# A change to a kernel

A Trainium2 kernel in raw Bass. Each change is traced through the code before it is run; then its result is given, and at the end why.

## The inputs

From the reference program:

~~~python
D_MODEL = 1024
BATCH = 1
SEQ = 512
DEPTH = 2
N_MIXERS = 2
ROPE_THETA = 500000.0
RMS_EPS = 1e-6
Q_BLOCK = 128
MLA_HEADS = 16
MLA_NOPE = 128
MLA_ROPE = 64
MLA_V = 128
MLA_QK = MLA_NOPE + MLA_ROPE
MLA_Q_LORA = 384
MLA_KV_LORA = 256
MLA_IN = MLA_Q_LORA + MLA_KV_LORA + MLA_ROPE + MLA_HEADS * MLA_V
NSA_HEADS = 16
NSA_GROUPS = 4
NSA_HPG = NSA_HEADS // NSA_GROUPS
NSA_DK = 96
NSA_DV = 64
NSA_ROT = NSA_DK // 4
CMP_LEN = 32
CMP_STRIDE = 16
SEL_LEN = 64
N_SELECT = 16
WINDOW = 512
NSA_Q_BLOCK = 64
SEL_FORCE = 1e4
NSA_SIZES = (NSA_HEADS * NSA_DK,
             NSA_GROUPS * NSA_DK, NSA_GROUPS * NSA_DV,
             NSA_GROUPS * NSA_DK, NSA_GROUPS * NSA_DV,
             NSA_GROUPS * NSA_DK, NSA_GROUPS * NSA_DV,
             3 * NSA_HEADS, NSA_HEADS * NSA_DV)
NSA_IN = sum(NSA_SIZES)
kernel_name = "hybrid_mla_nsa_gated_trunk"
_drawn_inputs = setup_inputs
def setup_inputs(seed: int = 0) -> dict:
    key = jax.random.key(seed)
    k = jax.random.split(key, 24)
    n_mla = (DEPTH + N_MIXERS - 1) // N_MIXERS
    n_nsa = (DEPTH + N_MIXERS - 2) // N_MIXERS
    def dense(kk, shape):
        return jax.random.normal(kk, shape, jnp.float32) * shape[-2] ** -0.5
    def gain(kk, shape):
        return 1.0 + 0.05 * jax.random.normal(kk, shape, jnp.float32)
    x = jax.random.normal(k[0], (BATCH, SEQ, D_MODEL), jnp.float32)
    offsets = jax.random.randint(k[1], (BATCH, 1), 0, 1024, dtype=jnp.int32)
    positions = offsets + jnp.arange(SEQ, dtype=jnp.int32)[None, :]
    return {
        "x": x,
        "positions": positions,
        "norm_g": gain(k[2], (DEPTH, D_MODEL)),
        "mla_w_in": dense(k[3], (n_mla, D_MODEL, MLA_IN)),
        "mla_g_cq": gain(k[4], (n_mla, MLA_Q_LORA)),
        "mla_w_uq": dense(k[5], (n_mla, MLA_Q_LORA, MLA_HEADS * MLA_QK)),
        "mla_g_ckv": gain(k[6], (n_mla, MLA_KV_LORA)),
        "mla_w_ukv": dense(k[7], (n_mla, MLA_KV_LORA, MLA_HEADS * (MLA_NOPE + MLA_V))),
        "mla_g_q": gain(k[8], (n_mla, MLA_QK)),
        "mla_g_k": gain(k[9], (n_mla, MLA_QK)),
        "mla_w_out": dense(k[10], (n_mla, MLA_HEADS * MLA_V, D_MODEL)),
        "nsa_w_in": dense(k[11], (n_nsa, D_MODEL, NSA_IN)),
        "nsa_g_q": gain(k[12], (n_nsa, NSA_DK)),
        "nsa_g_k": gain(k[13], (n_nsa, 3, NSA_DK)),
        "nsa_pe_k": 0.02 * jax.random.normal(k[14], (n_nsa, CMP_LEN, NSA_DK), jnp.float32),
        "nsa_w1_k": dense(k[15], (n_nsa, CMP_LEN * NSA_DK, NSA_DK)),
        "nsa_w2_k": dense(k[16], (n_nsa, NSA_DK, NSA_DK)),
        "nsa_pe_v": 0.02 * jax.random.normal(k[17], (n_nsa, CMP_LEN, NSA_DV), jnp.float32),
        "nsa_w1_v": dense(k[18], (n_nsa, CMP_LEN * NSA_DV, NSA_DV)),
        "nsa_w2_v": dense(k[19], (n_nsa, NSA_DV, NSA_DV)),
        "nsa_w_out": dense(k[20], (n_nsa, NSA_HEADS * NSA_DV, D_MODEL)),
    }
def setup_inputs(seed=0):
    import zlib
    import numpy as np
    out = dict(_drawn_inputs(seed))
    spreads = {}
    factors = {'norm_g': 3.798,
     'mla_g_cq': 8.0,
     'mla_g_ckv': 7.961,
     'mla_g_q': 8.0,
     'mla_g_k': 8.0,
     'nsa_g_q': 8.0,
     'nsa_g_k': 8.0,
     'nsa_pe_k': 8.0,
     'nsa_pe_v': 64.0}
    for name, (base, spread) in spreads.items():
        noise = np.random.default_rng([zlib.crc32(name.encode()), seed]).standard_normal(out[name].shape)
        drawn = base * np.exp(spread * noise) if base else spread * noise
        out[name] = __import__('jax').numpy.asarray(drawn.astype(out[name].dtype))
    for name, factor in factors.items():
        out[name] = (out[name] * factor).astype(out[name].dtype)
    return out
~~~

## The kernel

This version passes the check below. Parts that the changes do not touch are left out, as marked.

~~~python
from contextlib import ExitStack
import numpy as np
import concourse.bass as bass
from concourse import mybir
F32 = mybir.dt.float32
F32R = mybir.dt.float32r
BF16 = mybir.dt.bfloat16
I32 = mybir.dt.int32
ACT = mybir.ActivationFunctionType
ALU = mybir.AluOpType
AX = mybir.AxisListType
P = 128
SEQ, DM = 512, 1024
NT = SEQ // P
EPS = 1e-6
# ... lines 16 to 18 left out
H = 16
NOPE, ROPE, DV0 = 128, 64, 128
QK = NOPE + ROPE
HQK = QK // 2
# ... lines 23 to 25 left out
ZZ = H * DV0
HALF0 = ROPE // 2
WQ, WKV = QK, NOPE + DV0
G, HPG, DK, DV = 4, 4, 96, 64
ROT = DK // 4
HALF1 = ROT // 2
LCMP, STRIDE = 32, 16
NCMP = (SEQ - LCMP) // STRIDE + 1
NC = 32
QW = H * DK
KVW = 3 * G * (DK + DV)
KC, VC, KS, VS, KW, VW = 0, 384, 640, 1024, 1280, 1664
GW = 3 * H
Z1 = H * DV
FREQS = HALF0 + HALF1
KP = 4
CW = 512
# ... lines 43 to 49 left out
        self.eng, self.sem, self.n, self.base = eng, sem, 0, 0
    def link(self, ins):
        ins.then_inc(self.sem, 1)
        self.n += 1
        self.eng.wait_ge(self.sem, self.base + self.n)
# ... lines 55 to 60 left out
def mm3(nc, out, a, b, start, stop):
    nc.tensor.matmul(out, a[0], b[0], start=start, stop=False)
    nc.tensor.matmul(out, a[0], b[1], start=False, stop=False)
    return nc.tensor.matmul(out, a[1], b[0], start=False, stop=stop)
def trunk(nc, x, positions, inv_freq, norm_g, mla_w_in, mla_g_cq, mla_w_uq, mla_g_ckv, mla_w_ukv,
          mla_g_q, mla_g_k, mla_w_out, nsa_w_in, nsa_g_q, nsa_g_k, nsa_pe_k, nsa_w1_k, nsa_w2_k,
          nsa_pe_v, nsa_w1_v, nsa_w2_v, nsa_w_out, out):
    with ExitStack() as whole:
        names = set()
        def sem(name):
            assert name not in names
            names.add(name)
            return whole.enter_context(nc.semaphore(name))
        def sb(ctx, name, shape, dt=F32):
            return ctx.enter_context(nc.sbuf_tensor(name, shape, dt))
        keep = lambda name, shape, dt=F32: sb(whole, name, shape, dt)
        whole.enter_context(nc.allow_non_contiguous_dma(reason="gains and positions are short"))
        bank = [whole.enter_context(nc.psum_tensor(f"bank{b}", [P, 512], F32)) for b in range(8)]
        x_sb = keep("x_sb", [P, NT, DM])
        ident = keep("ident", [P, P])
        identb = keep("identb", [P, P], BF16)
# ... lines 82 to 84 left out
        minus_half = keep("minus_half", [P, 16])
        tcos = keep("tcos", [P, NT + 1, FREQS])
        tsin = keep("tsin", [P, NT + 1, FREQS])
# ... lines 88 to 91 left out
        gq1 = keep("gq1", [P, DK])
        gk1 = keep("gk1", [P, 3, DK])
        w_raw = [keep(f"w_raw{s}", [P, KP, CW]) for s in range(2)]
        w_landed = [sem(f"w_landed{s}") for s in range(2)]
        w_hi_made, w_lo_made, w_used = sem("w_hi_made"), sem("w_lo_made"), sem("w_used")
        acc_done, acc_free = sem("acc_done"), sem("acc_free")
        piece_base, acc_base = [0], [0]
# ... lines 99 to 257 left out
            def _(act):
                act.wait_ge(table_ready, 1)
                nc.scalar.activation(tsin[:, :, :].rearrange("p t f -> p (t f)"), red[:, :], ACT.Sin)
                nc.scalar.activation(tcos[:, :, :].rearrange("p t f -> p (t f)"), quarter[:, :],
                                     ACT.Sin).then_inc(tables_done, 1)
                act.wait_ge(tables_done, 1)
        def transpose_block(ctx, tag, src, kt, gain, dst_hi, dst_lo, norm=None, before=None):
# ... lines 265 to 285 left out
            def _(pool):
                o = Order(pool, pool_o)
                for t in range(NT if norm else 0):
                    n = len(norm)
                    pool.wait_ge(act_o, n * (t + 1))
                    o.link(nc.gpsimd.tensor_scalar(ms[:, t, 0:n], ms[:, t, 0:n], EPS, None, ALU.add))
                    nc.gpsimd.tensor_tensor(ms[:, t, 0:n], ms[:, t, 0:n], minus_half[:, 0:n],
                                            ALU.pow).then_inc(factor, 1)
                if before:
                    before(pool)
# ... lines 296 to 324 left out
            def _(sp):
                load(sp)
            @block.scalar
            def _(act):
                split_hi(act, lambda *a: None)
            @block.gpsimd
            def _(pool):
                split_lo(pool)
            @block.tensor
            def _(pe):
                products(pe)
            @block.vector
            def _(dve):
                evacuation(dve)
        with ExitStack() as layer:
            z_sb = sb(layer, "z_sb", [P, NT, ZZ])
# ... lines 341 to 348 left out
                    h_hi = sb(ph, "h_hi", [P, DM // P, SEQ], F32R)
                    h_lo = sb(ph, "h_lo", [P, DM // P, SEQ], F32R)
# ... lines 351 to 364 left out
                    def _(act):
                        for t in range(NT):
                            nc.scalar.activation(junk[:, :], c_sb[:, t, CQ + CKV:CC], ACT.Square,
                                                 scale=float(QK) ** -0.5, accum_out=kpe_ms[:, t, 1:2]
                                                 ).then_inc(kpe_sq, 1)
                            act.wait_ge(kpe_sq, t + 1)
                        for t in range(NT):
                            nc.scalar.activation(z_sb[:, t, :], z_sb[:, t, :], ACT.Silu).then_inc(silu_done, 1)
# ... lines 373 to 392 left out
            with ExitStack() as ctx:
# ... lines 394 to 517 left out
                def _(act):
# ... lines 519 to 534 left out
                    def high(n, a, t):
                        act.wait_ge(x_done, 4 * n + t + 1)
                        nc.scalar.activation(qkT_hi[a][:, :, t * P:(t + 1) * P],
                                             x_bank[t % 2][0:HQK, :].rearrange("p (a t) -> p a t", a=4),
                                             ACT.Copy).then_inc(x_hi, 1)
                    def exponential(h, a, i):
                        act.wait_ge(max_done, 4 * h + i + 1)
                        keys = (i + 1) * P
                        nc.scalar.activation(prob[:, i % 2, 0:keys], score_bank[i % 2][:, 0:keys], ACT.Exp,
                                             bias=negmax[:, a, i:i + 1], accum_out=rowsum[:, a, i:i + 1]
# ... lines 545 to 570 left out
                def _(pool):
                    o = Order(pool, pool_sem)
                    def factor(n, t):
                        pool.wait_ge(squares, 4 * n + t + 1)
                        o.link(nc.gpsimd.tensor_tensor(ms[:, t, :], ms[:, t, :], kpe_ms[:, t, :], ALU.add))
                        nc.gpsimd.tensor_tensor(ms[:, t, :], ms[:, t, :], minus_half[:, 0:2],
                                                ALU.pow).then_inc(factors, 1)
                        pool.wait_ge(factors, 4 * n + t + 1)
                        nc.gpsimd.tensor_tensor(kn[:, t, 0:ROPE], kpe_sb[:, t, :],
                                                ms[:, t, 1:2].to_broadcast([P, ROPE]), ALU.mult)
                    def rotate(n, a):
                        pool.wait_ge(qk_scaled, 4 * n + 2 * a + 2)
                        tt = slice(2 * a, 2 * a + 2)
                        x1, x2 = qn[:, tt, 0:HALF0], qn[:, tt, HALF0:ROPE]
                        cos, sin = tcos[:, tt, 0:HALF0], tsin[:, tt, 0:HALF0]
# ... lines 586 to 590 left out
                        nc.gpsimd.tensor_tensor(x2, rot[:, 2], rot[:, 3], ALU.add).then_inc(qk_rotated, 1)
# ... lines 592 to 600 left out
                def _(dve):
                    o = Order(dve, dve_sem)
                    def split_weights(n, a):
                        dve.wait_ge(wh_hi_made, n + 1)
                        nc.vector.tensor_tensor(wh_lo[a][:, :], wh_raw[:, :], wh_hi[a][:, :].bitcast(F32),
                                                ALU.subtract).then_inc(wh_ready, 1)
                    def scale(n, t):
                        dve.wait_ge(v_out, 4 * n + t + 1)
                        dve.wait_ge(factors, 4 * n + t + 1)
                        src = p_bank[t % 2]
                        nc.vector.scalar_tensor_tensor(qn[:, t, :], src[:, 0:QK], ms[:, t, 0:1], gq0[:, :],
                                                       ALU.mult, ALU.mult).then_inc(qk_scaled, 1)
                        nc.vector.scalar_tensor_tensor(kn[:, t, ROPE:QK], src[:, QK:QK + NOPE],
                                                       ms[:, t, 1:2], gk0[:, ROPE:QK], ALU.mult,
                                                       ALU.mult).then_inc(p_free, 1)
                    def low(n, a, t):
                        dve.wait_ge(x_hi, 4 * n + t + 1)
                        at = slice(t * P, (t + 1) * P)
                        nc.vector.tensor_tensor(qkT_lo[a][:, :, at],
                                                x_bank[t % 2][0:HQK, :].rearrange("p (a t) -> p a t", a=4),
                                                qkT_hi[a][:, :, at].bitcast(F32), ALU.subtract).then_inc(x_free, 1)
# ... lines 622 to 629 left out
                    def gate(h, a, i):
# ... lines 631 to 633 left out
                        nc.vector.scalar_tensor_tensor(at, o_bank[:, 0:DV0], rinv[:, i:i + 1], at, ALU.mult,
                                                       ALU.mult).then_inc(o_free, 1)
# ... lines 636 to 663 left out
                    with dve.Fori(0, H - 4, 2) as h:
                        o.base, o.n = h * NT, 0
                        step(h, 0, True, True)
                        step(h + 1, 1, True, True)
                    o.base, o.n = (H - 4) * NT, 0
                    for h in range(H - 4, H):
                        step(h, h % 2, h + 1 < H, h + 2 < H)
            with ExitStack() as ph:
                o_hi = sb(ph, "o_hi", [P, ZZ // P, SEQ], F32R)
                o_lo = sb(ph, "o_lo", [P, ZZ // P, SEQ], F32R)
                with ExitStack() as ctx:
                    transpose_block(ctx, "o0", z_sb, ZZ // P, None, o_hi, o_lo)
                with ExitStack() as ctx:
                    def evacuate(what, t, c0, width, acc):
                        at = x_sb[:, t, bass.ds(c0, width)]
                        return nc.vector.tensor_tensor(at, acc, at, ALU.add)
                    run_stream(ctx, [(mla_w_out[0], 0, CW, DM // CW, "x")], o_hi, o_lo, evacuate, "dve")
        with ExitStack() as layer:
            z_sb = sb(layer, "z1_sb", [P, NT, Z1])
            mixer = ExitStack()
# ... lines 684 to 689 stand in the diff
                with ExitStack() as ctx:
# ... lines 691 to 876 stand in the diff
                qT_hi = [sb(ctx, f"qT_hi{a}", [DK, SEQ], F32R) for a in range(2)]
                qT_lo = [sb(ctx, f"qT_lo{a}", [DK, SEQ], F32R) for a in range(2)]
                prob = sb(ctx, "prob1", [P, 3, SEQ])
                probT = sb(ctx, "probT1", [P, 2, SEQ])
                negmax = sb(ctx, "negmax1", [P, 2, U])
                sums = sb(ctx, "sums1", [P, 2, U])
                coef = sb(ctx, "coef1", [P, U])
                c_s = sb(ctx, "c_s", [P, NT, NC])
                c_e = sb(ctx, "c_e", [P, NT, NC])
                c_eT = sb(ctx, "c_eT", [P, P])
                c_max = sb(ctx, "c_max", [P, NT])
                c_sum = sb(ctx, "c_sum", [P, NT])
                c_coef = sb(ctx, "c_coef", [P, NT])
                o_sw = sb(ctx, "o_sw", [P, NT, 2, DV])
                o_c = sb(ctx, "o_c", [P, NT, DV])
                score_bank, pt_bank, o_bank, c_bank = bank[0:3], bank[3:5], bank[5:7], bank[7]
                x_done, x_hi, q_ready, q_staged = sem("x_done1"), sem("x_hi1"), sem("q_ready1"), sem("q_staged")
                s_done, max_done, exp_done = sem("s_done1"), sem("max_done1"), sem("exp_done1")
                t_done, pt_ready, pv_done = sem("t_done1"), sem("pt_ready1"), sem("pv_done1")
                pt_ready_act, coef_done = sem("pt_ready_act1"), sem("coef_done")
                c_done, c_left, c_shift, c_exp, ct_done, ct_ready, cv_done, cv_left = (sem(n) for n in (
                    "c_done", "c_left", "c_shift", "c_exp", "ct_done", "ct_ready", "cv_done", "cv_left"))
                o_left, mixed, dve_s, pool_s = sem("o_left"), sem("mixed"), sem("dve_o2"), sem("pool_o2")
                block = ctx.enter_context(nc.Block())
# ... lines 901 to 905 left out
                def heads(eng, step):
# ... lines 907 to 914 left out
                def _(pe):
                    def turn_q(n):
                        pe.wait_ge(q_staged, n + 1)
                        for t in range(NT):
                            last = nc.tensor.transpose(c_bank[0:DK, t * P:(t + 1) * P],
                                                       q_stage[:, t, :], ident[:, :])
                        last.then_inc(x_done, 1)
                    def scores(h, a, u):
                        i, b = UNITS[u]
                        tok, keys = slice(i * P, (i + 1) * P), (i + 1) * P
                        dst = score_bank[u % 3]
# ... lines 926 to 929 left out
                    def compressed_scores(h, a):
                        for i in range(NT):
                            tok = slice(i * P, (i + 1) * P)
                            last = mm3(nc, c_bank[:, i * NC:(i + 1) * NC], (qT_hi[a][:, tok], qT_lo[a][:, tok]),
                                       (kcT_hi[:, h // HPG, :], kcT_lo[:, h // HPG, :]), start=True, stop=True)
                        last.then_inc(c_done, 1)
                    def turn_probs(h, u):
                        pe.wait_ge(exp_done, U * h + u + 1)
                        for j in range(UNITS[u][0] + 1):
                            last = nc.tensor.transpose(pt_bank[u % 2][:, j * P:(j + 1) * P],
                                                       prob[:, u % 3, j * P:(j + 1) * P], ident[:, :])
                        last.then_inc(t_done, 1)
                    def values(h, a, u):
# ... lines 943 to 949 left out
                        for j in range(i + 1):
                            c0 = (VS, VW)[b]
                            last = nc.tensor.matmul(o_bank[a][:, at_of(u) * DV:(at_of(u) + 1) * DV],
# ... lines 953 to 955 left out
                        last.then_inc(pv_done, 1)
# ... lines 957 to 992 left out
                def _(act):
                    def high(n, a):
                        act.wait_ge(x_done, n + 1)
                        nc.scalar.activation(qT_hi[a][:, :], c_bank[0:DK, :], ACT.Copy).then_inc(x_hi, 1)
# ... lines 997 to 1048 left out
                    def low(n, a):
                        dve.wait_ge(x_hi, n + 1)
                        nc.vector.tensor_tensor(qT_lo[a][:, :], c_bank[0:DK, :], qT_hi[a][:, :].bitcast(F32),
                                                ALU.subtract).then_inc(q_ready, 1)
# ... lines 1053 to 1137 left out
                    def _(sp):
                        for t in range(NT):
                            sp.dma_start(out[0, t * P:(t + 1) * P, :], x_sb[:, t, :]).then_inc(stored, 16)
                        sp.wait_ge(stored, 16 * NT)
# ... lines 1142 to 1144 left out
def kernel(**inputs):
# ... lines 1146 to 1151 left out
    for name in _INS:
        a = np.ascontiguousarray(inputs[name])
        arrays[f"in_{name}"] = a
        args.append(nc.dram_tensor(f"in_{name}", a.shape, mybir.dt.from_np(a.dtype), kind="ExternalInput").ap())
# ... lines 1156 to 1159 left out
~~~

## The check

Each version is built for the chip and then run in the instruction-level simulator with its race detector on. The run must end, and the outputs must be finite and agree with the reference within bounds. A version can fail by a data race, a semaphore race, a deadlock, NaN or inf, wrong values, a read of memory that it has not written, or a refusal by the build. The simulator fills memory that was never written with NaN and refuses most reads of bytes that still belong to an earlier tile. The race detector takes semaphore waits and drains, with what follows from them, as order. Queue order serves between TensorE's matmuls and transposes, except in the row-tile case below; on another engine it does not order a compute instruction's write after an earlier compute instruction's read, whatever the distance. It also counts as data races, when nothing orders them, two engines on one PSUM bank and 32-partition quadrant, reads included; two matmuls from different row tiles of one tiling mode into one bank and quadrant; and two Pool instructions in which different Q7 cores both read or both write the same 16 partitions, the cores being counted from each operand's start partition. A wait on an engine's compute instruction covers its earlier compute instructions. Most reads of SBUF or PSUM bytes last written under another tensor's name are refused, padding included.

## Change 1, to the kernel above

~~~diff
--- before.py
+++ after.py
@@ -684,6 +684,9 @@
             qs = sb(mixer, "qs", [P, NT, QW])
             kv = sb(mixer, "kv", [P, NT, KVW])
             gates = sb(mixer, "gates", [P, NT, GW])
+            kcT_hi = sb(mixer, "kcT_hi", [DK, G, NC], F32R)
+            kcT_lo = sb(mixer, "kcT_lo", [DK, G, NC], F32R)
+            vcmp = sb(mixer, "vcmp", [NC, G, DV])
             with ExitStack() as ph:
                 h_hi = sb(ph, "h1_hi", [P, DM // P, SEQ], F32R)
                 h_lo = sb(ph, "h1_lo", [P, DM // P, SEQ], F32R)
@@ -691,186 +694,315 @@
                     transpose_block(ctx, "x1", x_sb, DM // P, g_x[:, 1, :], h_hi, h_lo, norm=[(0, DM)])
                 with ExitStack() as ctx:
                     def evacuate(what, t, c0, width, acc):
-                        dst = {"q": qs, "kv": kv, "g": gates, "z": z_sb}[what]
+                        dst = {"q": qs, "kv": kv, "g": gates}[what]
                         return nc.vector.tensor_copy(dst[:, t, bass.ds(c0, width)], acc)
                     w = nsa_w_in[0]
                     run_stream(ctx, [(w, 0, CW, QW // CW, "q"), (w, QW, G * DK, KVW // (G * DK), "kv"),
-                                     (w, QW + KVW, GW, 1, "g"), (w, QW + KVW + GW, CW, Z1 // CW, "z")],
+                                     (w, QW + KVW, GW, 1, "g")],
                                h_hi, h_lo, evacuate, "dve")
+                with ExitStack() as ctx:
+                    w_hi = [sb(ctx, f"w_hi{s}_z", [P, KP, CW], F32R) for s in range(2)]
+                    w_lo = [sb(ctx, f"w_lo{s}_z", [P, KP, CW], F32R) for s in range(2)]
+                    sq = [sb(ctx, f"sq1_{s}", [P, G * DK]) for s in range(2)]
+                    rot = sb(ctx, "rot1", [P, 4, G, HALF1])
+                    ct = sb(ctx, "ct", [DK, G, SEQ])
+                    w1 = sb(ctx, "w1", [DK, LCMP, DK])
+                    w1v = w1[:, :, :].rearrange("d l e -> d (l e)")[0:DV, 0:LCMP * DV].rearrange("d (l e) -> d l e", e=DV)
+                    w2k, w2v = sb(ctx, "w2k", [DK, DK]), sb(ctx, "w2v", [DV, DV])
+                    pek, pev = sb(ctx, "pek", [LCMP, DK]), sb(ctx, "pev", [LCMP, DV])
+                    pekT, pevT = sb(ctx, "pekT", [DK, LCMP]), sb(ctx, "pevT", [DV, LCMP])
+                    biask, biasv = sb(ctx, "biask", [DK, 1]), sb(ctx, "biasv", [DV, 1])
+                    hidk, hidv = sb(ctx, "hidk", [DK, G, NC]), sb(ctx, "hidv", [DV, G, NC])
+                    kcmp = sb(ctx, "kcmp", [NC, G, DK])
+                    item = []
+                    for t in range(NT):
+                        for b, c0 in ((1, KS), (2, KW)):
+                            item.append((kv[:, t, c0:c0 + G * DK], gk1[:, b, :], t, P))
+                    for t in range(NT):
+                        for c0 in range(0, QW, G * DK):
+                            item.append((qs[:, t, c0:c0 + G * DK], gq1[:, :], t, P))
+                    KCMP = 16
+                    item.insert(KCMP, (kcmp[:, :, :].rearrange("p g d -> p (g d)"), gk1[:, 0, :], NT, NC))
+                    mean = sb(ctx, "mean1", [P, len(item), G])
+                    small_in, w1_in, squared, averaged, factor1 = (sem(n) for n in (
+                        "small_in", "w1_in", "squared1", "averaged1", "factor1"))
+                    dve_s, pool_s, normed1, turned1, copied1 = (sem(n) for n in (
+                        "dve_o1", "pool_o1", "normed1", "turned1", "copied1"))
+                    hidden, z_free, hid_clear, kc_hi, gate_act, cmp_out = (sem(n) for n in (
+                        "hidden", "z_free", "hid_clear", "kc_hi", "gate_act", "cmp_out"))
+                    p0, a0 = piece_base[0], acc_base[0]
+                    CHUNKS = Z1 // CW
+                    piece_base[0] += 2 * CHUNKS
+                    acc_base[0] += NT * CHUNKS
+                    wz = nsa_w_in[0].rearrange("(k p) c -> p k c", p=P)
+                    block = ctx.enter_context(nc.Block())
+                    T_KC, T_PE, T_HIDK, T_VC, T_HIDV, T_CMP, T_KCT = 4, 5, 6, 10, 11, 12, 13
+                    C_KC, C_PE, C_BIASK, C_VC, C_BIASV = 4, 5, 6, 10, 11
+                    @block.sync
+                    def _(sp):
+                        def load(g):
+                            sp.wait_ge(w_lo_made, p0 + g - 1)
+                            c0 = QW + KVW + GW + g // 2 * CW
+                            sp.dma_start(w_raw[g % 2][:, :, :], wz[:, g % 2 * KP:(g % 2 + 1) * KP, c0:c0 + CW]
+                                         ).then_inc(w_landed[g % 2], 16)
+                        load(0)
+                        load(1)
+                        sp.dma_start(w1[:, :, :], nsa_w1_k[0].rearrange("(l d) e -> d l e", d=DK)).then_inc(w1_in, 16)
+                        for dst, src in ((w2k[:, :], nsa_w2_k[0]), (w2v[:, :], nsa_w2_v[0]),
+                                         (pek[:, :], nsa_pe_k[0]), (pev[:, :], nsa_pe_v[0])):
+                            sp.dma_start(dst, src).then_inc(small_in, 16)
+                        load(2)
+                        load(3)
+                        sp.wait_ge(turned1, T_HIDK)
+                        sp.dma_start(w1v, nsa_w1_v[0].rearrange("(l d) e -> d l e", d=DV)).then_inc(w1_in, 16)
+                    @block.tensor
+                    def _(pe):
+                        def turn_c(c0, width, g, b):
+                            for t in range(NT):
+                                last = nc.tensor.transpose(bank[b][0:width, t * P:(t + 1) * P],
+                                                           kv[:, t, c0 + g * width:c0 + (g + 1) * width], ident[:, :])
+                            last.then_inc(turned1, 1)
+                        def turn_kc():
+                            for g in range(G):
+                                turn_c(KC, DK, g, 4 + g)
+                        def turn_pe():
+                            pe.wait_ge(small_in, 64)
+                            pe.wait_ge(copied1, 1)
+                            nc.tensor.transpose(bank[4][0:DK, 0:LCMP], pek[:, :], ident[0:LCMP, 0:LCMP])
+                            nc.tensor.transpose(bank[4][0:DV, LCMP:2 * LCMP], pev[:, :],
+                                                ident[0:LCMP, 0:LCMP]).then_inc(turned1, 1)
+                        def bias(w, peT, d, b, copies):
+                            pe.wait_ge(copied1, copies)
+                            for l in range(LCMP):
+                                nc.tensor.matmul(bank[b][0:d, 0:1], w[:, l, :], peT[:, l:l + 1],
+                                                 start=l == 0, stop=l == LCMP - 1)
+                        def hidden_layer(w, d, b):
+                            for l in range(LCMP):
+                                rhs = ct[0:d, :, l:l + (NCMP - 1) * STRIDE + 1:STRIDE]
+                                last = nc.tensor.matmul(bank[b][0:d, 0:G * NCMP].rearrange("p (g n) -> p g n", g=G),
+                                                        w[:, l, :], rhs, start=l == 0, stop=l == LCMP - 1)
+                            last.then_inc(turned1, 1)
+                        def bias_k():
+                            pe.wait_ge(w1_in, 16)
+                            bias(w1, pekT, DK, 5, C_PE)
+                        def turn_vc(half):
+                            if half:
+                                pe.wait_ge(copied1, C_BIASK + 2)
+                            turn_c(VC, DV, 2 * half, 4)
+                            turn_c(VC, DV, 2 * half + 1, 7)
+                        def bias_v():
+                            pe.wait_ge(w1_in, 32)
+                            bias(w1v, pevT, DV, 4, C_VC)
+                        def second_layers():
+                            pe.wait_ge(hidden, 2)
+                            for g in range(G):
+                                nc.tensor.matmul(bank[5][0:NC, g * DK:(g + 1) * DK], hidk[:, g, :], w2k[:, :],
+                                                 start=True, stop=True)
+                            for g in range(G):
+                                last = nc.tensor.matmul(bank[6][0:NC, g * DV:(g + 1) * DV], hidv[:, g, :], w2v[:, :],
+                                                        start=True, stop=True)
+                            last.then_inc(turned1, 1)
+                        def turn_k_cmp():
+                            pe.wait_ge(normed1, KCMP + 1)
+                            for g in range(G):
+                                last = nc.tensor.transpose(bank[7][0:DK, g * NC:(g + 1) * NC], kcmp[:, g, :],
+                                                           ident[0:NC, 0:NC])
+                            last.then_inc(turned1, 1)
+                        beside = {0: turn_kc, 1: turn_pe, 2: bias_k, 3: lambda: hidden_layer(w1, DK, 6),
+                                  4: lambda: turn_vc(0), 5: lambda: turn_vc(1), 6: bias_v,
+                                  7: lambda: hidden_layer(w1v, DV, 7), 10: second_layers, 15: turn_k_cmp}
+                        slot = 0
+                        for c in range(CHUNKS):
+                            for j in range(2):
+                                pe.wait_ge(w_lo_made, p0 + 2 * c + j + 1)
+                                for t in range(NT):
+                                    if j == 0 and c > 0:
+                                        pe.wait_ge(z_free, NT * (c - 1) + t + 1)
+                                    tok = slice(t * P, (t + 1) * P)
+                                    for k in range(KP):
+                                        kt = j * KP + k
+                                        last = mm3(nc, bank[t][:, :], (h_hi[:, kt, tok], h_lo[:, kt, tok]),
+                                                   (w_hi[j][:, k, :], w_lo[j][:, k, :]),
+                                                   start=kt == 0, stop=kt == DM // P - 1)
+                                    if j:
+                                        last.then_inc(acc_done, 1)
+                                    elif t == NT - 1:
+                                        last.then_inc(w_used, 1)
+                                    if slot in beside:
+                                        beside[slot]()
+                                    slot += 1
+                                if j:
+                                    nc.tensor.matmul(bank[5][0:1, 0:2], identb[:, 0:1], identb[:, 0:2], start=True,
+                                                     stop=True).then_inc(w_used, 1)
+                    @block.scalar
+                    def _(act):
+                        def high(g):
+                            act.wait_ge(w_landed[g % 2], ((p0 + g) // 2 + 1) * 16)
+                            act.wait_ge(w_used, p0 + g - 1)
+                            nc.scalar.activation(w_hi[g % 2][:, :, :], w_raw[g % 2][:, :, :],
+                                                 ACT.Copy).then_inc(w_hi_made, 1)
+                        def square(n):
+                            if n >= 2:
+                                act.wait_ge(averaged, n - 1)
+                            if n == KCMP:
+                                act.wait_ge(cmp_out, 1)
+                            src, _, _, rows = item[n]
+                            nc.scalar.activation(sq[n % 2][0:rows, :], src, ACT.Square).then_inc(squared, 1)
+                        def silu_z(c, t):
+                            act.wait_ge(acc_done, a0 + NT * c + t + 1)
+                            nc.scalar.activation(z_sb[:, t, c * CW:(c + 1) * CW], bank[t][:, :],
+                                                 ACT.Silu).then_inc(z_free, 1)
+                        high(0)
+                        high(1)
+                        nc.scalar.activation(gates[:, :, :], gates[:, :, :], ACT.Tanh, scale=0.5).then_inc(gate_act, 1)
+                        for n in range(6):
+                            square(n)
+                        high(2)
+                        for n in range(6, 9):
+                            square(n)
+                        for t in range(NT):
+                            silu_z(0, t)
+                            square(9 + t)
+                        high(3)
+                        act.wait_ge(hid_clear, 1)
+                        for hid, bi, d, b, t_at, c_at in ((hidk, biask, DK, 6, T_HIDK, C_BIASK),
+                                                          (hidv, biasv, DV, 7, T_HIDV, C_BIASV)):
+                            act.wait_ge(turned1, t_at)
+                            act.wait_ge(copied1, c_at)
+                            nc.scalar.activation(hid[:, :, 0:NCMP],
+                                                 bank[b][0:d, 0:G * NCMP].rearrange("p (g n) -> p g n", g=G),
+                                                 ACT.Silu, bias=bi[:, 0:1]).then_inc(hidden, 1)
+                        for n in range(9 + NT, len(item)):
+                            square(n)
+                        for t in range(NT):
+                            silu_z(1, t)
+                        act.wait_ge(turned1, T_KCT)
+                        nc.scalar.activation(kcT_hi[:, :, :], bank[7][0:DK, 0:G * NC].rearrange("p (g n) -> p g n", g=G),
+                                             ACT.Copy).then_inc(kc_hi, 1)
+                    @block.gpsimd
+                    def _(pool):
+                        o = Order(pool, pool_s)
+                        def low(g):
+                            pool.wait_ge(w_hi_made, p0 + g + 1)
+                            nc.gpsimd.tensor_tensor(w_lo[g % 2][:, :, :], w_raw[g % 2][:, :, :],
+                                                    w_hi[g % 2][:, :, :].bitcast(F32), ALU.subtract).then_inc(w_lo_made, 1)
+                        def factor(n):
+                            pool.wait_ge(averaged, n + 1)
+                            m = mean[0:item[n][3], n, :]
+                            o.link(nc.gpsimd.tensor_scalar(m, m, 1.0 / DK, EPS, ALU.mult, ALU.add))
+                            nc.gpsimd.tensor_tensor(m, m, minus_half[0:item[n][3], 0:G], ALU.pow).then_inc(factor1, 1)
+                        low(0)
+                        low(1)
+                        nc.gpsimd.memset(hidk[:, :, :], 0.0)
+                        nc.gpsimd.memset(hidv[:, :, :], 0.0).then_inc(hid_clear, 1)
+                        for n in range(6):
+                            factor(n)
+                        low(2)
+                        for n in range(6, 12):
+                            factor(n)
+                        low(3)
+                        for n in range(12, len(item)):
+                            factor(n)
+                    @block.vector
+                    def _(dve):
+                        o = Order(dve, dve_s)
+                        def average(n):
+                            rows = item[n][3]
+                            dve.wait_ge(squared, n + 1)
+                            nc.vector.tensor_reduce(mean[0:rows, n, :], sq[n % 2][0:rows, :].rearrange("p (g d) -> p g d", g=G),
+                                                    AX.X, ALU.add).then_inc(averaged, 1)
+                        def norm_rotate(n):
+                            src, gain, t, rows = item[n]
+                            dve.wait_ge(factor1, n + 1)
+                            for g in range(G):
+                                x = src[:, g * DK:(g + 1) * DK]
+                                last = nc.vector.scalar_tensor_tensor(x, x, mean[0:rows, n, g:g + 1], gain[0:rows],
+                                                                      ALU.mult, ALU.mult)
+                            o.link(last)
+                            x = src.rearrange("p (g d) -> p g d", g=G)
+                            x1, x2 = x[:, :, 0:HALF1], x[:, :, HALF1:ROT]
+                            cos = tcos[0:rows, t, HALF0:FREQS].unsqueeze(1).to_broadcast([rows, G, HALF1])
+                            sin = tsin[0:rows, t, HALF0:FREQS].unsqueeze(1).to_broadcast([rows, G, HALF1])
+                            ro = [rot[0:rows, a] for a in range(4)]
+                            nc.vector.tensor_tensor(ro[0], x1, cos, ALU.mult)
+                            nc.vector.tensor_tensor(ro[1], x2, sin, ALU.mult)
+                            nc.vector.tensor_tensor(ro[2], x2, cos, ALU.mult)
+                            o.link(nc.vector.tensor_tensor(ro[3], x1, sin, ALU.mult))
+                            nc.vector.tensor_tensor(x1, ro[0], ro[1], ALU.subtract)
+                            nc.vector.tensor_tensor(x2, ro[2], ro[3], ALU.add).then_inc(normed1, 1)
+                            dve.wait_ge(normed1, n + 1)
+                        def copy_out(dst, b, rows, c0=0, c1=512):
+                            nc.vector.tensor_copy(dst, bank[b][0:rows, c0:c1]).then_inc(copied1, 1)
+                        def copies_k():
+                            for g in range(G):
+                                dve.wait_ge(turned1, g + 1)
+                                copy_out(ct[:, g, :], 4 + g, DK)
+                            dve.wait_ge(turned1, T_PE)
+                            nc.vector.tensor_copy(pekT[:, :], bank[4][0:DK, 0:LCMP])
+                            copy_out(pevT[:, :], 4, DV, LCMP, 2 * LCMP)
+                        def bias_k():
+                            dve.wait_ge(turned1, T_HIDK)
+                            copy_out(biask[:, :], 5, DK, 0, 1)
+                        def copies_v():
+                            for g in range(G):
+                                dve.wait_ge(turned1, T_HIDK + g + 1)
+                                copy_out(ct[0:DV, g, :], (4, 7)[g % 2], DV)
+                        def bias_v():
+                            dve.wait_ge(turned1, T_HIDV)
+                            copy_out(biasv[:, :], 4, DV, 0, 1)
+                        def compressed():
+                            dve.wait_ge(turned1, T_CMP)
+                            nc.vector.tensor_copy(vcmp[:, :, :], bank[6][0:NC, 0:G * DV].rearrange("p (g d) -> p g d", g=G))
+                            nc.vector.tensor_copy(kcmp[:, :, :], bank[5][0:NC, 0:G * DK].rearrange("p (g d) -> p g d", g=G)
+                                                  ).then_inc(cmp_out, 1)
+                        before = {2: copies_k, 8: bias_k, 10: copies_v, 13: bias_v, KCMP: compressed}
+                        for n in range(len(item)):
+                            if n in before:
+                                before[n]()
+                            average(n)
+                            if n:
+                                norm_rotate(n - 1)
+                        norm_rotate(len(item) - 1)
+                        dve.wait_ge(gate_act, 1)
+                        nc.vector.tensor_scalar(gates[:, :, :], gates[:, :, :], 0.5, 0.5, ALU.mult, ALU.add)
+                        dve.wait_ge(kc_hi, 1)
+                        nc.vector.tensor_tensor(kcT_lo[:, :, :], bank[7][0:DK, 0:G * NC].rearrange("p (g n) -> p g n", g=G),
+                                                kcT_hi[:, :, :].bitcast(F32), ALU.subtract)
             kT_hi = sb(mixer, "kT_hi", [DK, 2, G, SEQ], F32R)
             kT_lo = sb(mixer, "kT_lo", [DK, 2, G, SEQ], F32R)
-            kcT_hi = sb(mixer, "kcT_hi", [DK, G, NC], F32R)
-            kcT_lo = sb(mixer, "kcT_lo", [DK, G, NC], F32R)
             v_diag = sb(mixer, "v_diag", [P, G, NT, DV])
             with ExitStack() as ctx:
-                sq = sb(ctx, "sq1", [P, QW])
-                mean = sb(ctx, "mean1", [P, 16])
-                rot = sb(ctx, "rot1", [P, 4, 16, HALF1])
-                kcT = sb(ctx, "kcT", [DK, G, SEQ])
-                vcT = sb(ctx, "vcT", [DV, G, SEQ])
-                w1k = sb(ctx, "w1k", [DK, LCMP, DK])
-                w1v = sb(ctx, "w1v", [DV, LCMP, DV])
-                w2k, w2v = sb(ctx, "w2k", [DK, DK]), sb(ctx, "w2v", [DV, DV])
-                pek, pev = sb(ctx, "pek", [LCMP, DK]), sb(ctx, "pev", [LCMP, DV])
-                pekT, pevT = sb(ctx, "pekT", [DK, LCMP]), sb(ctx, "pevT", [DV, LCMP])
-                biask, biasv = sb(ctx, "biask", [DK, 1]), sb(ctx, "biasv", [DV, 1])
-                hidk, hidv = sb(ctx, "hidk", [DK, G, NC]), sb(ctx, "hidv", [DV, G, NC])
-                kcmp, vcmp = sb(ctx, "kcmp", [NC, G, DK]), sb(ctx, "vcmp", [NC, G, DV])
-                loaded1, dve_s, mean_ready, factor1 = sem("loaded1"), sem("dve_o1"), sem("mean_ready1"), sem("factor1")
-                normed_b, turned1, copied1 = sem("normed1"), sem("turned1"), sem("copied1")
-                hi1, silu1, gate1, pool_s, spread = sem("hi1"), sem("silu1"), sem("gate1"), sem("pool_o1"), sem("spread1")
+                kt_turned, kt_hi, kt_lo, spread, clear = (sem(n) for n in (
+                    "kt_turned", "kt_hi", "kt_lo", "spread", "v_clear"))
                 block = ctx.enter_context(nc.Block())
-                work = []
-                for t in range(NT):
-                    work.append((lambda t=t: qs[:, t, 0:QW].rearrange("p (h d) -> p h d", d=DK), H, gq1[:, :], t))
-                    for b, c0 in ((1, KS), (2, KW)):
-                        work.append((lambda t=t, c0=c0: kv[:, t, c0:c0 + G * DK].rearrange("p (h d) -> p h d", d=DK),
-                                     G, gk1[:, b, :], t))
-                LOADS = 8
-                def norm_rotate(dve, o, view, heads, gain, t, rows, number):
-                    x = view[0:rows]
-                    s = sq[0:rows, 0:heads * DK].rearrange("p (h d) -> p h d", d=DK)
-                    o.link(nc.vector.tensor_tensor(s, x, x, ALU.mult))
-                    nc.vector.tensor_reduce(mean[0:rows, 0:heads], s, AX.X, ALU.add).then_inc(mean_ready, 1)
-                    dve.wait_ge(factor1, number)
-                    wide = lambda a: a.to_broadcast([rows, heads, DK])
-                    o.link(nc.vector.tensor_tensor(x, x, mean[0:rows, 0:heads].unsqueeze(2).to_broadcast([rows, heads, DK]), ALU.mult))
-                    o.link(nc.vector.tensor_tensor(x, x, gain[0:rows].unsqueeze(1).to_broadcast([rows, heads, DK]), ALU.mult))
-                    x1, x2 = x[:, :, 0:HALF1], x[:, :, HALF1:ROT]
-                    cos = tcos[0:rows, t, HALF0:FREQS].unsqueeze(1).to_broadcast([rows, heads, HALF1])
-                    sin = tsin[0:rows, t, HALF0:FREQS].unsqueeze(1).to_broadcast([rows, heads, HALF1])
-                    r = [rot[0:rows, a, 0:heads, :] for a in range(4)]
-                    nc.vector.tensor_tensor(r[0], x1, cos, ALU.mult)
-                    nc.vector.tensor_tensor(r[1], x2, sin, ALU.mult)
-                    nc.vector.tensor_tensor(r[2], x2, cos, ALU.mult)
-                    o.link(nc.vector.tensor_tensor(r[3], x1, sin, ALU.mult))
-                    nc.vector.tensor_tensor(x1, r[0], r[1], ALU.subtract)
-                    nc.vector.tensor_tensor(x2, r[2], r[3], ALU.add).then_inc(normed_b, 1)
-                    dve.wait_ge(normed_b, number)
                 @block.sync
                 def _(sp):
-                    for dst, src in ((w1k[:, :, :], nsa_w1_k[0].rearrange("(l d) e -> d l e", d=DK)),
-                                     (w1v[:, :, :], nsa_w1_v[0].rearrange("(l d) e -> d l e", d=DV)),
-                                     (w2k[:, :], nsa_w2_k[0]), (w2v[:, :], nsa_w2_v[0]),
-                                     (pek[:, :], nsa_pe_k[0]), (pev[:, :], nsa_pe_v[0])):
-                        sp.dma_start(dst, src).then_inc(loaded1, 16)
-                    sp.wait_ge(spread, 2)
+                    sp.wait_ge(clear, 1)
                     for i in range(NT):
-                        sp.dma_start(v_diag[i * NC:(i + 1) * NC, :, i, :], vcmp[:, :, :]).then_inc(loaded1, 16)
-                    sp.wait_ge(loaded1, 16 * (6 + NT))
+                        sp.dma_start(v_diag[i * NC:(i + 1) * NC, :, i, :], vcmp[:, :, :]).then_inc(spread, 16)
+                    sp.wait_ge(spread, 16 * NT)
+                @block.gpsimd
+                def _(pool):
+                    nc.gpsimd.memset(v_diag[:, :, :, :], 0.0).then_inc(clear, 1)
                 @block.tensor
                 def _(pe):
-                    for g in range(G):
+                    for u in range(2 * G):
+                        c0, g = (KS, KW)[u // G], u % G
                         for t in range(NT):
-                            last = nc.tensor.transpose(bank[g][0:DK, t * P:(t + 1) * P],
-                                                       kv[:, t, KC + g * DK:KC + (g + 1) * DK], ident[:, :])
-                        last.then_inc(turned1, 1)
-                    for g in range(G):
-                        for t in range(NT):
-                            last = nc.tensor.transpose(bank[4 + g][0:DV, t * P:(t + 1) * P],
-                                                       kv[:, t, VC + g * DV:VC + (g + 1) * DV], ident[:, :])
-                        last.then_inc(turned1, 1)
-                    pe.wait_ge(loaded1, 16 * 6)
-                    pe.wait_ge(copied1, 1)
-                    nc.tensor.transpose(bank[0][0:DK, 0:LCMP], pek[:, :], ident[0:LCMP, 0:LCMP])
-                    nc.tensor.transpose(bank[0][0:DV, LCMP:2 * LCMP], pev[:, :],
-                                        ident[0:LCMP, 0:LCMP]).then_inc(turned1, 1)
-                    pe.wait_ge(copied1, 9)
-                    for w1, srcT, peT, bb, bh, d in ((w1k, kcT, pekT, 1, 2, DK), (w1v, vcT, pevT, 3, 4, DV)):
-                        for l in range(LCMP):
-                            nc.tensor.matmul(bank[bb][0:d, 0:1], w1[:, l, :], peT[:, l:l + 1],
-                                             start=l == 0, stop=l == LCMP - 1)
-                        for l in range(LCMP):
-                            rhs = srcT[:, :, l:l + (NCMP - 1) * STRIDE + 1:STRIDE]
-                            last = nc.tensor.matmul(bank[bh][0:d, 0:G * NCMP].rearrange("p (g n) -> p g n", g=G),
-                                                    w1[:, l, :], rhs, start=l == 0, stop=l == LCMP - 1)
-                        last.then_inc(turned1, 1)
-                    pe.wait_ge(silu1, 2)
-                    for g in range(G):
-                        last = nc.tensor.matmul(bank[5][0:NC, g * DK:(g + 1) * DK], hidk[:, g, :], w2k[:, :],
-                                                start=True, stop=True)
-                    last.then_inc(turned1, 1)
-                    for g in range(G):
-                        last = nc.tensor.matmul(bank[6][0:NC, g * DV:(g + 1) * DV], hidv[:, g, :], w2v[:, :],
-                                                start=True, stop=True)
-                    last.then_inc(turned1, 1)
-                    pe.wait_ge(normed_b, 1)
-                    for g in range(G):
-                        last = nc.tensor.transpose(bank[7][0:DK, g * NC:(g + 1) * NC], kcmp[:, g, :],
-                                                   ident[0:NC, 0:NC])
-                    last.then_inc(turned1, 1)
-                    pe.wait_ge(normed_b, 1 + len(work))
-                    for b, c0 in enumerate((KS, KW)):
-                        for g in range(G):
-                            u = b * G + g
-                            if u >= 4:
-                                pe.wait_ge(hi1, u - 4 + 1 + 1)
-                                pe.wait_ge(copied1, 12 + u - 4 + 1)
-                            for t in range(NT):
-                                last = nc.tensor.transpose(bank[u % 4][0:DK, t * P:(t + 1) * P],
-                                                           kv[:, t, c0 + g * DK:c0 + (g + 1) * DK], ident[:, :])
-                            last.then_inc(turned1, 1)
+                            last = nc.tensor.transpose(bank[u][0:DK, t * P:(t + 1) * P],
+                                                       kv[:, t, c0 + g * DK:c0 + (g + 1) * DK], ident[:, :])
+                        last.then_inc(kt_turned, 1)
                 @block.scalar
                 def _(act):
-                    nc.scalar.activation(gates[:, :, :], gates[:, :, :], ACT.Sigmoid)
-                    for t in range(NT):
-                        nc.scalar.activation(z_sb[:, t, :], z_sb[:, t, :], ACT.Silu).then_inc(gate1, 1)
-                    act.wait_ge(turned1, 11)
-                    act.wait_ge(copied1, 11)
-                    nc.scalar.activation(hidk[:, :, 0:NCMP], bank[2][0:DK, 0:G * NCMP].rearrange("p (g n) -> p g n", g=G),
-                                         ACT.Silu, bias=biask[:, 0:1]).then_inc(silu1, 1)
-                    nc.scalar.activation(hidv[:, :, 0:NCMP], bank[4][0:DV, 0:G * NCMP].rearrange("p (g n) -> p g n", g=G),
-                                         ACT.Silu, bias=biasv[:, 0:1]).then_inc(silu1, 1)
-                    act.wait_ge(turned1, 14)
-                    nc.scalar.activation(kcT_hi[:, :, :], bank[7][0:DK, 0:G * NC].rearrange("p (g n) -> p g n", g=G),
-                                         ACT.Copy).then_inc(hi1, 1)
                     for u in range(2 * G):
-                        act.wait_ge(turned1, 15 + u)
-                        nc.scalar.activation(kT_hi[:, u // G, u % G, :], bank[u % 4][0:DK, :],
-                                             ACT.Copy).then_inc(hi1, 1)
-                @block.gpsimd
-                def _(pool):
-                    o = Order(pool, pool_s)
-                    nc.gpsimd.memset(hidk[:, :, :], 0.0)
-                    nc.gpsimd.memset(hidv[:, :, :], 0.0)
-                    nc.gpsimd.memset(v_diag[:, :, :, :], 0.0).then_inc(spread, 1)
-                    for number, (rows, heads) in enumerate([(NC, G)] + [(P, w[1]) for w in work]):
-                        pool.wait_ge(mean_ready, number + 1)
-                        m = mean[0:rows, 0:heads]
-                        o.link(nc.gpsimd.tensor_scalar(m, m, 1.0 / DK, EPS, ALU.mult, ALU.add))
-                        nc.gpsimd.tensor_tensor(m, m, minus_half[0:rows, 0:heads], ALU.pow).then_inc(factor1, 1)
+                        act.wait_ge(kt_turned, u + 1)
+                        nc.scalar.activation(kT_hi[:, u // G, u % G, :], bank[u][0:DK, :], ACT.Copy).then_inc(kt_hi, 1)
                 @block.vector
                 def _(dve):
-                    o = Order(dve, dve_s)
-                    for g in range(G):
-                        dve.wait_ge(turned1, g + 1)
-                        nc.vector.tensor_copy(kcT[:, g, :], bank[g][0:DK, :]).then_inc(copied1, 1)
-                    for g in range(G):
-                        dve.wait_ge(turned1, G + g + 1)
-                        nc.vector.tensor_copy(vcT[:, g, :], bank[4 + g][0:DV, :]).then_inc(copied1, 1)
-                    dve.wait_ge(turned1, 9)
-                    nc.vector.tensor_copy(pekT[:, :], bank[0][0:DK, 0:LCMP])
-                    nc.vector.tensor_copy(pevT[:, :], bank[0][0:DV, LCMP:2 * LCMP]).then_inc(copied1, 1)
-                    dve.wait_ge(turned1, 11)
-                    dve.wait_ge(spread, 1)
-                    nc.vector.tensor_copy(biask[:, :], bank[1][0:DK, 0:1]).then_inc(copied1, 1)
-                    nc.vector.tensor_copy(biasv[:, :], bank[3][0:DV, 0:1]).then_inc(copied1, 1)
-                    dve.wait_ge(turned1, 13)
-                    nc.vector.tensor_copy(vcmp[:, :, :], bank[6][0:NC, 0:G * DV].rearrange("p (g d) -> p g d", g=G)
-                                          ).then_inc(spread, 1)
-                    o.link(nc.vector.tensor_copy(kcmp[:, :, :],
-                                                 bank[5][0:NC, 0:G * DK].rearrange("p (g d) -> p g d", g=G)))
-                    norm_rotate(dve, o, kcmp[:, :, :], G, gk1[:, 0, :], NT, NC, 1)
-                    dve.wait_ge(hi1, 1)
-                    nc.vector.tensor_tensor(kcT_lo[:, :, :], bank[7][0:DK, 0:G * NC].rearrange("p (g n) -> p g n", g=G),
-                                            kcT_hi[:, :, :].bitcast(F32), ALU.subtract).then_inc(copied1, 1)
-                    for number, (view, heads, gain, t) in enumerate(work):
-                        norm_rotate(dve, o, view(), heads, gain, t, P, number + 2)
                     for u in range(2 * G):
-                        dve.wait_ge(hi1, 2 + u)
-                        nc.vector.tensor_tensor(kT_lo[:, u // G, u % G, :], bank[u % 4][0:DK, :],
-                                                kT_hi[:, u // G, u % G, :].bitcast(F32),
-                                                ALU.subtract).then_inc(copied1, 1)
+                        dve.wait_ge(kt_hi, u + 1)
+                        nc.vector.tensor_tensor(kT_lo[:, u // G, u % G, :], bank[u][0:DK, :],
+                                                kT_hi[:, u // G, u % G, :].bitcast(F32), ALU.subtract).then_inc(kt_lo, 1)
             with ExitStack() as ctx:
                 U = 2 * NT
                 q_stage = sb(ctx, "q_stage", [P, NT, DK])
~~~

### Trace

1. Hunks in order. (a) `kcT_hi` and `kcT_lo` move up within `mixer`, and `vcmp` moves to `mixer`. (b) `run_stream` loses its "z" part. (c) A new block streams z through banks 0-3 and, beside it on banks 4-7, does the compression, norms and rotations; new semaphores `z_free`, `squared`, `averaged` and others; bases advance by 4 pieces and 8 accumulators. (d) The old block shrinks to the kT transposes on banks 0-7, the split, and the `v_diag` spread.

2. Counts of `turned1`. `turn_kc` gives 1-4, `turn_pe` 5, K `hidden_layer` 6, `turn_vc` 7-8 and 9-10, V `hidden_layer` 11, `second_layers` 12, `turn_k_cmp` 13. `T_PE`=5, `T_HIDK`=6, `T_HIDV`=11, `T_CMP`=12 and `T_KCT`=13 agree. `copied1`: ct 1-4, `pevT` 5, `biask` 6, V copies 7-10, `biasv` 11; the C constants agree.

3. Weight stream. `load(g)` waits `w_lo_made` at `p0 + g - 1`, so piece g-2 was split before `w_raw[g % 2]` is refilled. `high(2)` waits `w_used` p0+1, set by the t=3 product of c=0, j=0; `high(3)` waits p0+2, set by the dummy matmul after slot 7. `low` follows `w_hi_made`, so it inherits the release of `w_lo`. The landed count needs an even p0: the shortened stream has 3+5+1=9 chunks of two pieces, 18, even; earlier parity rests on 8 or 16 K tiles per stream, in pieces of 4. The stream body is left out.

4. z accumulation. Bank t opens at kt 0 and closes at kt 7, one group per bank. At c=1 the wait `z_free` >= t+1 precedes each bank's first matmul, and `silu_z(0,t)` gives it. Columns start at 1536+1920+48=3504, with g//2 choosing 512. This is the z slice, and `h_hi` is indexed by the same kt.

5. Could the dummy matmul on bank 5 meet a DVE read? After slot 7, PE has passed `copied1` >= `C_BIASK + 2`, which follows the `biask` read. After slot 15 it has passed `normed1` >= 17, behind the `kcmp` copy. Both orders hold.

6. Other bank reuse. Bank 4: ct g=0 (`copied1` 1), then pe (`copied1` 5 inside `bias_k`), then V g=0 and g=2 (waits 8 and 10), then `biasv`. Bank 7: ct g=3, V g=1, V g=3, V hidden after 10, then `kcmp` transposes after `hidden` 2. Bank 6: ct g=2, K hidden, then `vcmp` after `hidden` 2. Each writer follows the prior reader by a wait.

7. `ct` and `w1` reuse. `copies_v` waits `turned1` 7 or more, past K hidden at 6; the V DMA waits 6, which covers `bias_k` as well, since MATMULs complete in order by the Trainium skill's TensorE page. Of `ct` and `w1`, V matmuls read only `ct[0:64]` and `w1v`, and wait `w1_in` 32 and `copied1` 10. For l=31 the slice ends at 31+480=511, inside 512.

8. Deadlock, first trips. ACT: highs 0 and 1, tanh, squares 0-5. DVE: averages 0 and 1, `norm_rotate(0)`, then `copies_k` at n=2. PE slot 1 needs `small_in` 64 and `copied1` 1; `T_PE` comes next and slot 2 needs 5. Pool delivers factors 0-5 before `low(2)`, so DVE gets to `norm_rotate(5)` with nothing from `high(2)`.

9. Middle trips. `high(2)` needs slot 3 products only. DVE n=8 needs `turned1` 6 from slot 3. Slot 5 waits `copied1` 8; DVE reaches n=10 after average 9, whose square follows `silu_z(0,0)`, fed by slot 4. `silu_z(0,1)` is fed by slot 5's product, issued before its beside call. Slots 6 and 7 then run, `silu_z(0,3)` and square 12 finish, and `high(3)` gets `w_used`. DVE n=13 does `bias_v` after square 12, before needing square 13, so ACT gets `C_BIASV`. Factor 11 precedes `low(3)`, so `norm_rotate(11)` is free too.

10. Last trips. There are 8+16+1=25 items. `square(16)` waits `cmp_out`; DVE gives it before average 16, after `turned1` 12 from slot 10, which needs `hidden` 2, already issued by ACT before square 13. Slot 15 waits `normed1` 17 after its `acc_done`; squares all precede `silu_z(1,t)`. ACT then takes `turned1` 13, DVE `kc_hi`. No cycle inside the block.

11. Norm hazards. `square(n)` waits `averaged` n-1, freeing `sq[n % 2]`. In `norm_rotate` the four products link, the four `rot` writes link, and `normed1` n+1 closes reads of `rot`. `kcmp` reaches the normaliser through `cmp_out`, `squared`, `averaged` and `factor1`. `mean` has one slice per item.

12. Unwritten bytes. `hidk` and `hidv` are fully zeroed; `hid_clear` precedes SiLU, so column 31 is 0. `kcmp` row 31 is 0 with mean EPS, finite. Partial rows at item 16 are read only in 0:32. Tanh at half scale, then 0.5x+0.5, equals the old sigmoid.

13. Space. Visible keeps: 36896 bytes. Layer: 16384+24576+30720+768+1024+1024=74496. h: 32768. New context: 32768+3072+768+8192+12288+640+640+256+1024+1536+400 plus biases, about 61650. Sum 205810 against about 208 KiB, leaving about 7,000 for unseen gains. `gq0` and `gk0`, if 192 wide, take 1536. The shape of `g_x` is left out; as a per-K-tile column it takes 64 bytes, while a broadcast of 8192 would not fit. The printed lines do not decide this.

14. `acc_base[0] += NT * CHUNKS` advances by 8, `acc_done` also rises by 8, but `acc_free` does not: releases go to `z_free`. Would a later stream wait for `acc_free` against `acc_base`? That wait is left out. An output stream of 2 chunks by 4 tiles has 8 accumulators and might fit 8 banks without any such wait. This is the largest open risk, a hang if it applies.

15. The second block. Bank u is written once, read by ACT after `kt_turned` u+1, then by DVE after `kt_hi` u+1. `v_diag` is cleared before the spread DMAs through `clear`, and SP waits all 64. `vcmp` comes from the previous block. Nothing open.

16. Weighing. The printed lines show no failure; the unseen `acc_free` wait and the gain sizes stay as risks, the former first. The riskiest new access is the bank 5 dummy write beside DVE reads, closed by `pe.wait_ge(copied1, C_BIASK + 2)` and `pe.wait_ge(normed1, KCMP + 1)`. The forecast is a pass with moderate confidence.

Verdict before the run: it passes the check (chance of passing: 62 in 100).

### Result

The version deadlocked.

~~~text
DeadlockException: Deadlock detected!
simulate(): machine quiescent with 31 timeline(s) still parked — deadlock:
  core 0 I-7335: parked on SemWait { wait: SyncWait { sync_type: semaphore, id: 104, ant_name: Some("w_used"), wait_mode: sem_ge_reg, wait_value: None, wait_reg: Some("Activation_tmp_7332") }, receive_overhead_ns: 8 }
  core 0 I-7355: parked on SemWait { wait: SyncWait { sync_type: semaphore, id: 102, ant_name: Some("w_hi_made"), wait_mode: sem_ge_reg, wait_value: None, wait_reg: Some("Pool_tmp_7352") }, receive_overhead_ns: 35 }
  core 0 I-7379: parked on SemWait { wait: SyncWait { sync_type: semaphore, id: 106, ant_name: Some("acc_free"), wait_mode: sem_ge_reg, wait_value: None, wait_reg: Some("PE_tmp_7376") }, receive_overhead_ns: 29 }
[cut]
~~~

## Trying a fix

Step 14 found it: `PE_tmp_7376` belongs to the wait on `acc_free`, short by the 8 releases sent to `z_free`; `w_used` and `w_hi_made` likely stall behind it. The message is cut after three of 31 timelines. SiLU must release through `acc_free`, counted from `a0`.

~~~diff
--- before.py
+++ after.py
@@ -729,6 +729,6 @@
                     dve_s, pool_s, normed1, turned1, copied1 = (sem(n) for n in (
                         "dve_o1", "pool_o1", "normed1", "turned1", "copied1"))
-                    hidden, z_free, hid_clear, kc_hi, gate_act, cmp_out = (sem(n) for n in (
-                        "hidden", "z_free", "hid_clear", "kc_hi", "gate_act", "cmp_out"))
+                    hidden, hid_clear, kc_hi, gate_act, cmp_out = (sem(n) for n in (
+                        "hidden", "hid_clear", "kc_hi", "gate_act", "cmp_out"))
                     p0, a0 = piece_base[0], acc_base[0]
                     CHUNKS = Z1 // CW
@@ -818,5 +818,5 @@
                                 for t in range(NT):
                                     if j == 0 and c > 0:
-                                        pe.wait_ge(z_free, NT * (c - 1) + t + 1)
+                                        pe.wait_ge(acc_free, a0 + NT * (c - 1) + t + 1)
                                     tok = slice(t * P, (t + 1) * P)
                                     for k in range(KP):
@@ -852,5 +852,5 @@
                             act.wait_ge(acc_done, a0 + NT * c + t + 1)
                             nc.scalar.activation(z_sb[:, t, c * CW:(c + 1) * CW], bank[t][:, :],
-                                                 ACT.Silu).then_inc(z_free, 1)
+                                                 ACT.Silu).then_inc(acc_free, 1)
                         high(0)
                         high(1)
~~~

Eight SiLU releases now match the advance of `acc_base`, and at `c` = 1 the PE wait keeps its meaning if `acc_free` equals `a0` when the block opens. That equality rests on left-out lines, but one release per accumulator is likely. In this block the increments come from one engine in order, so no semaphore race is expected within it. Space is unchanged. A wrong value or a race hidden by the hang remains possible; a pass is likelier. Chance of passing: 86 in 100.

The patched version passed the check.

The run confirms that the 8 releases were what was missing, and it bears out the guess at left-out lines that `acc_free` stands at `a0` when the block opens; it was not run on a chip. The patch cures the fault and gives up no overlap. "SiLU must release through `acc_free`" is too strong: 8 increments made elsewhere after the SiLUs would also restore the total. No run tested a hunk alone.

## Why change 1 failed

A base must advance with the increments made on every semaphore read against it. The rule comes from the code, which carries these counters from stream to stream; before the change the z products went through `run_stream`, likely keeping both in step. A chip would hang too (not run): the Trainium skill's page on debugging hangs lists unsatisfiable semaphore waits as a usual cause.

The trace in hindsight. Step 14 reached the place, then supposed that a stream of 8 accumulators "might fit 8 banks without any such wait". No printed line supported that, and step 16 let the forecast of a pass stand beside it.

The printed code leaned the other way. `acc_done, acc_free = sem("acc_done"), sem("acc_free")` is created once beside `piece_base, acc_base = [0], [0]`, as one set of counters. The replacement for the z part of `run_stream` kept `acc_done` with `a0` but gave the release to a private semaphore. A mismatch in a carried count is a fault to follow to the next user.

The end of step 8 has a slip. In the loop `norm_rotate(5)` comes after `average(6)`, and ACT issues `square(6)` only after `high(2)`, so without `high(2)` DVE gets no further than `norm_rotate(4)`. That hides no cycle, since what `high(2)` waits for needs nothing from DVE past `copies_k`, and the patched version passes with those lines unchanged. The space worry of step 13 is settled by the same pass: the patch changes no SBUF allocation.

To carry over. When a hand-written block replaces part of a shared stream, check for each carried base that the block makes, on every semaphore counted from it, the increments that the later waits derive from its advance, including the release that it moved to a new name. Here 8 accumulators mean 8 increments on each of `acc_done` and `acc_free`, while 4 pieces mean 4 on `w_used` but two DMAs, 32 in all, on each `w_landed`.
